# A change to a kernel

A Trainium2 kernel in Tile. Each change is traced through the code before it is run; then its result is given, and at the end why.

## The inputs

From the reference program:

~~~python
D_MODEL = 1024
BATCH = 1
SEQ = 256
DEPTH = 2
GRID_W = 64
CTX_LEN = 256
N_MIXERS = 4
MIX_RET, MIX_NAT, MIX_POOL, MIX_SWA = 0, 1, 2, 3
N_RET = len(range(MIX_RET, DEPTH, N_MIXERS))
N_NAT = len(range(MIX_NAT, DEPTH, N_MIXERS))
N_POOL = len(range(MIX_POOL, DEPTH, N_MIXERS))
N_SWA = len(range(MIX_SWA, DEPTH, N_MIXERS))
EPS = 1e-6
NEG_INF = -1e30
ROPE_BASE = 10000.0
FFN_HIDDEN = 2816
RET_HEADS = 4
RET_QK_DIM = D_MODEL // RET_HEADS
RET_V_DIM = 2 * RET_QK_DIM
RET_CHUNK = 128
NAT_HEADS = 16
NAT_HEAD_DIM = D_MODEL // NAT_HEADS
NAT_KH = 8
NAT_KW = 16
POOL_WINDOWS = (2, 4, 8, 16)
POOL_GROUPS = len(POOL_WINDOWS)
POOL_GROUP_DIM = D_MODEL // POOL_GROUPS
SWA_Q_HEADS = 16
SWA_KV_HEADS = 4
SWA_HEAD_DIM = D_MODEL // SWA_Q_HEADS
SWA_WINDOW = 128
SWA_BLOCK = 128
RMS_EPS = 1e-6
Q_BLOCK = 128
NEG_INF_2 = -1e30
T5_BUCKETS = 32
T5_MAX_EXACT = T5_BUCKETS // 2
T5_MAX_DISTANCE = 1024
DIFF_HEADS = 4
DIFF_HEAD_DIM = 64
MOBA_HEADS = 4
MOBA_HEAD_DIM = 128
def setup_inputs(seed=0):
    out = dict(first_inputs(seed))
    for name, value in second_inputs(seed + 1).items():
        if name != "x":
            out[name + "_2"] = value
    return out
def setup_inputs(seed=0):
    import zlib
    import numpy as np
    out = dict(_drawn_inputs(seed))
    spreads = {}
    factors = {'norm_g': 3.723,
     'ret_gn_g': 8.0,
     'nat_rpb': 8.0,
     'mla_q_norm_2': 5.756,
     'mla_kv_norm_2': 2.858}
    for name, (base, spread) in spreads.items():
        noise = np.random.default_rng([zlib.crc32(name.encode()), seed]).standard_normal(out[name].shape)
        drawn = base * np.exp(spread * noise) if base else spread * noise
        out[name] = jnp.asarray(drawn.astype(out[name].dtype))
    for name, factor in factors.items():
        out[name] = (out[name] * factor).astype(out[name].dtype)
    return out
~~~

## The kernel

This version passes the check below. Parts that the changes do not touch are left out, as marked.

~~~python
import math
from contextlib import ExitStack
from functools import partial
from types import SimpleNamespace
import numpy as np
import concourse.bass as bass
from concourse import mybir
F32 = mybir.dt.float32
F32R = mybir.dt.float32r
BF = mybir.dt.bfloat16
I32 = mybir.dt.int32
AF = mybir.ActivationFunctionType
OP = mybir.AluOpType
AX = mybir.AxisListType
D = 1024
NK = 8
FH = 22
# ... lines 18 to 30 left out
NOP = _Nop()
# ... lines 32 to 39 left out
class Pipe:
# ... lines 41 to 45 left out
    def add(self, stages):
# ... lines 47 to 58 left out
class Prog:
    def __init__(self, nc, tc, ctx, io, plan):
        self.io = io
        self.tc = tc
        self.rec = plan is None
        self.plan = [] if plan is None else plan
        if self.rec:
            self.nc = self.pinned = NOP
# ... lines 67 to 85 left out
        self.bg = []
# ... lines 87 to 89 left out
    def const(self, name, shape, dt=F32):
        if self.rec:
            return NOP
        return self.cpool.tile(shape, dt, name=name)
    def small(self, n, dt=F32):
        if self.rec:
            return NOP
        return self.sm.tile([128, n], dt, name=f"sm{n}")
    def psum(self):
        if self.rec:
            return NOP
        return self.pp.tile([128, 512], F32, name="ps")
    def slot(self, dt=F32):
        if self.rec:
            return NOP
        i = self.free_slots.pop(0)
        t = self.spool.tile([128, 512], dt, name=f"s{i}")
        self.where[id(t)] = (i, t)
        return t
    def rslot(self):
        return self.slot(F32R)
    def free(self, *ts):
        if self.rec:
            return
        for t in ts:
            i, _ = self.where.pop(id(t))
            self.free_slots.append(i)
    STAGE = 3
    SPLIT = 4
    def _dma_to(self, n):
        while self.ndma < min(n, len(self.plan)):
            ap, a, b, _ = self.plan[self.ndma]
            t = self.wst.tile([128, 1024], F32, name="wst")
# ... lines 123 to 126 left out
    def ensure(self, n):
        if self.rec:
            return
        n = min(self.nget + n, len(self.plan))
        while self.nsplit < n:
            i = self.nsplit
            if self.plan[i][3]:
# ... lines 134 to 136 left out
                self.ready[i] = self.staged.pop(i)
# ... lines 138 to 140 left out
            v = self.staged.pop(i)
            a, b = self.plan[i][1:3]
            h = self.wsp.tile([128, 1024], F32R, name="wh")
# ... lines 144 to 146 left out
            self.nc.scalar.activation(h, v, AF.Copy)
# ... lines 148 to 151 left out
    def get(self, ap, a, b, raw=False, ahead=2):
        if self.rec:
            self.plan.append((ap, a, b, raw))
            return (NOP, NOP)
        assert self.plan[self.nget][1:] == (a, b, raw), (self.nget, a, b)
        self.ensure(1 if raw else 1 + ahead)
        r = self.ready.pop(self.nget)
        self.nget += 1
        if self.bg and not raw and ahead:
            self.bg.pop(0)()
        return r
    def drain_bg(self):
        while self.bg:
            self.bg.pop(0)()
    def mm3(self, out, w, x, start, stop):
        mm = self.nc.tensor.matmul
        mm(out, w[0], x[0], start=start, stop=False)
        mm(out, w[0], x[1], start=False, stop=False)
        mm(out, w[1], x[0], start=False, stop=stop)
    def gemm(self, out, w, xs, k0=0, nk=None, first=True, last=True):
        nk = nk or len(xs)
        for i in range(nk):
            self.mm3(out, (w[0][:, i], w[1][:, i]), xs[k0 + i],
                     first and i == 0, last and i == nk - 1)
    def lead(self, src, halves, mm):
        for i, hv in enumerate(halves):
            src.stats(hv)
            src.bcast(hv)
            for k in range(NK):
                src.make(k, hv)
                if i + 1 < len(halves):
                    if k == 3:
                        src.stats(halves[i + 1])
                    if k == 5:
                        src.bcast(halves[i + 1])
                        src.make(0, halves[i + 1])
                mm(k, hv)
    def group(self, chunks, halves, src):
        accs = [self.psum() for _ in chunks]
        def mm(k, hv):
            _, a, b = hv
            hi, lo = src.x[k]
            for p, w in zip(accs, chunks):
                self.mm3(p[:, a:b], (w[0][:, k], w[1][:, k]), (hi[:, a:b], lo[:, a:b]), k == 0, k == NK - 1)
        self.lead(src, halves, mm)
        return src.x, accs
    def tail(self, halves, steps, src):
        for f in steps(halves[0]):
            f()
        s = steps(halves[1])
        for i, f in enumerate(s):
            f()
            if i == (0 if len(s) == 3 else 1):
                src.stats(halves[0])
            if i == (1 if len(s) == 3 else 2):
                src.bcast(halves[0])
                src.make(0, halves[0])
                src.make(1, halves[0])
    def split(self, hi, lo, src, scale=None):
        nc = self.nc
        if scale is None:
            nc.scalar.activation(hi, src, AF.Copy)
            nc.vector.tensor_sub(lo, src, hi.bitcast(F32))
        else:
            nc.scalar.activation(hi, src, AF.Copy, scale=scale)
            nc.vector.scalar_tensor_tensor(lo, src, scale, hi.bitcast(F32), op0=OP.mult, op1=OP.subtract)
    def st_add(self, src, a, b, last=False):
        nc = self.nc
        if self.acc is None:
            self.acc = self.slot()
            nc.scalar.activation(self.acc[:, a:b], src, AF.Square)
        else:
            sq = self.slot()
            nc.scalar.activation(sq[:, a:b], src, AF.Square)
            if last:
                self.acc_last = sq
            else:
                nc.vector.tensor_add(self.acc[:, a:b], self.acc[:, a:b], sq[:, a:b])
                self.free(sq)
    def pow_rstd(self, out, src, n, inv):
        self.nc.vector.tensor_scalar(out, src, inv, EPS, op0=OP.mult, op1=OP.add)
        self.nc.gpsimd.tensor_tensor(out, out, self.mhalf[:, :n], op=OP.pow)
    def st_rstd(self, a, b, last=True):
        nt = (b - a) // 128
        r = self.small(4)
        def sums(x):
            ps = self.psum()
            for t in range(nt):
                self.nc.tensor.matmul(ps[:, t:t + 1], x[:, a + t * 128:a + (t + 1) * 128], self.ones[:, :1],
                                      start=True, stop=True)
            return ps[:, :nt]
        if self.acc_last is None:
            self.pow_rstd(r[:, :nt], sums(self.acc), nt, 1.0 / D)
        else:
            e = self.small(4)
            self.nc.vector.tensor_scalar(e[:, :nt], sums(self.acc), 1.0 / D, EPS, op0=OP.mult, op1=OP.add)
            self.nc.vector.scalar_tensor_tensor(r[:, :nt], sums(self.acc_last), 1.0 / D, e[:, :nt],
                                                op0=OP.mult, op1=OP.add)
            self.nc.gpsimd.tensor_tensor(r[:, :nt], r[:, :nt], self.mhalf[:, :nt], op=OP.pow)
        if last:
            self.free(*[x for x in (self.acc, self.acc_last) if x is not None])
            self.acc = self.acc_last = None
        return r
    def bcast(self, r, nt):
        rb = self.psum()
        for t in range(nt):
            self.nc.tensor.matmul(rb[:, t * 128:(t + 1) * 128], r[:, t:t + 1].to_broadcast([128, 128]),
                                  self.ident, start=True, stop=True)
        return rb
    def ada(self, l, j, halves):
        prog, nc = self, self.nc
        T = halves[-1][2]
        class Src:
            def __init__(self):
                self.x = [None] * NK
                self.r, self.rb, self.done = {}, {}, set()
                self.tiles = []
            def stats(self, hv):
                v, a, b = hv
                if v not in self.r:
                    self.r[v] = prog.st_rstd(a, b, b == T)
            def bcast(self, hv):
                v, a, b = hv
                if v not in self.rb:
                    self.rb[v] = prog.bcast(self.r[v], (b - a) // 128)
            def make(self, k, hv):
                v, a, b = hv
                if (k, v) in self.done:
                    return
                self.done.add((k, v))
                if self.x[k] is None:
                    self.x[k] = prog.rslot(), prog.rslot()
                    self.tiles.extend(self.x[k])
                    self.x[k] = tuple(t[:, :T] for t in self.x[k])
                hi, lo = self.x[k]
                u = prog.slot()
                gs, sh = prog.mp(l, j, 1, k, v), prog.mp(l, j, 0, k, v)
                nc.vector.scalar_tensor_tensor(u[:, a:b], prog.h[k][:, a:b], gs, self.rb[v][:, :b - a],
                                               op0=OP.mult, op1=OP.mult)
                nc.scalar.activation(hi[:, a:b], u[:, a:b], AF.Identity, bias=sh)
                nc.vector.scalar_tensor_tensor(lo[:, a:b], u[:, a:b], sh, hi.bitcast(F32)[:, a:b],
                                               op0=OP.add, op1=OP.subtract)
                prog.free(u)
        return Src()
    def mp(self, l, j, kind, k, v):
        return self.P[l][:, 3 * j + kind, k, v:v + 1]
    def mod_tiles(self, l, group):
        j = group // 3
        nv = 2 if l == 0 or group in (0, 1, 2, 3, 4) else 1
        out = [(l, group, k, nv) for k in range(NK)]
        return out
    def queue_mod(self, groups, skip=0, params=True):
        if self.rec:
            return
        tiles = [x for l, g in groups for x in self.mod_tiles(l, g)][skip:]
        state = {"next": 0, "st": {}}
        def dma(n):
            while state["next"] < min(n, len(tiles)):
                l, g, k, nv = tiles[state["next"]]
                t = self.mst.tile([128, 1024], F32, name="mst")
                self.pinned.sync.dma_start(t, self.io["wm"][l, g * NK + k])
                state["st"][state["next"]] = t
                state["next"] += 1
        def one(i):
            def f():
                dma(i + 2)
                l, g, k, nv = tiles[i]
                t = state["st"].pop(i)
                for v in range(nv):
                    junk = self.junkp.tile([128, 1024], BF, name="junk")
                    self.pinned.vector.scalar_tensor_tensor(
                        junk, t, 1.0, self.sb[:, v], op0=OP.mult, op1=OP.mult,
                        accum_out=self.P[l][:, g, k, v:v + 1])
                if params and k == NK - 1:
                    self.mod_params(l, g, nv)
            return f
        self.bg += [one(i) for i in range(len(tiles))]
    def mod_params(self, l, g, nv):
        nc = self.nc
        p = self.P[l][:, g, :, :nv]
        nc.vector.tensor_add(p, p, self.bm[:, l, g, :].unsqueeze(2).to_broadcast([128, NK, nv]))
        j, kind = divmod(g, 3)
        if kind == 1:
            nc.vector.scalar_tensor_tensor(p, p, 1.0, self.ng[:, l, j, :].unsqueeze(2).to_broadcast([128, NK, nv]),
                                           op0=OP.add, op1=OP.mult)
        elif kind == 2 and j != 1:
            nc.vector.tensor_scalar(p, p, 0.5, None, op0=OP.mult)
    def ffn(self, l, f, j, halves, src, nxt, hook=None):
        nc, io = self.nc, self.io
        T = halves[-1][2]
        G = []
        def evac(a, b):
            s = self.slot()
            nc.scalar.activation(s[:, :T], a[:, :T], AF.Silu)
            nc.vector.tensor_mul(s[:, :T], s[:, :T], b[:, :T])
            if T == 512:
                hi, lo = self.rslot(), self.rslot()
                G.append((hi, lo))
                g = (hi, lo)
            else:
                t = self.rslot()
                G.append((t[:, :T], t[:, T:]))
                gt.append(t)
                g = G[-1]
# ... lines 356 to 366 stand in the diff
                p = self.psum()
                self.gemm(p[:, :T], w, xs)
                ab.append(p)
            evac(*ab)
            if T == 256 and m in hook:
                hook[m]()
        self.free(*src.tiles)
        parts = ((0, 8), (8, 8), (16, 6))
        for m in range(NK - 1 if T == 512 else NK):
            p = self.psum()
            for k0, n in parts:
                w = self.get(io["wout"][l, f, m, :, k0:k0 + n], n, 128)
                self.gemm(p[:, :T], w, G, k0, n, k0 == 0, k0 == 16)
            if m == NK - 1:
                self.ensure(3)
            self.residual(l, j, m, p, halves, True)
            if m == 1 and hook and T == 512:
                hook()
            if m >= 1 and T == 256:
                src = src2 = nxt() if m == 1 else src2
                for k in range(m + 1):
                    src.make(k)
        if T == 512:
            m = NK - 1
            ws = [self.get(io["wout"][l, f, m, :, k0:k0 + n], n, 128, ahead=0) for k0, n in parts]
            p = self.psum()
            def steps(hv):
                _, a, b = hv
                g = [(t[0][:, a:b], t[1][:, a:b]) for t in G]
                def step(w, k0, n):
                    def fn():
                        self.gemm(p[:, a:b], w, g, k0, n, k0 == 0, k0 == 16)
                        if k0 == 16:
                            self.residual(l, j, m, p, [hv], True)
# ... lines 401 to 403 left out
            self.tail(halves, steps, src)
# ... lines 405 to 410 left out
    def residual(self, l, j, m, p, halves, stats):
        for v, a, b in halves:
            self.nc.vector.scalar_tensor_tensor(self.h[m][:, a:b], p[:, a:b], self.mp(l, j, 2, m, v),
                                                self.h[m][:, a:b], op0=OP.mult, op1=OP.add)
        if stats:
            a, b = halves[0][1], halves[-1][2]
            self.st_add(self.h[m][:, a:b], a, b, m == NK - 1 and b - a == 256 and self.tail256)
    def ret_tables(self):
        nc, io = self.pinned, self.io
        d, z, s, t = (self.small(8) for _ in range(4)) if not self.rec else (NOP,) * 4
# ... lines 421 to 423 left out
        nc.gpsimd.dma_start(d, io["dec"].to_broadcast([128, 8]))
        nc.vector.memset(e, math.e)
        nc.vector.scalar_tensor_tensor(z, d, -1.0, d, op0=OP.mult, op1=OP.min)
        nc.gpsimd.tensor_tensor(z, e, z, op=OP.pow)
        nc.vector.tensor_scalar(s, z, 2.0, None, op0=OP.add)
# ... lines 429 to 432 left out
        for n in range(17, 0, -2):
            nc.vector.tensor_mul(t, t, z)
            nc.vector.tensor_scalar(t, t, 1.0 / n, None, op0=OP.add)
        nc.vector.tensor_mul(t, t, s)
        nc.vector.tensor_scalar(d, d, 0.0, None, op0=OP.min)
        nc.vector.scalar_tensor_tensor(lg, t, -2.0, d, op0=OP.mult, op1=OP.add)
        off, neg = self.const("lgoff", [128, 8]), self.const("lgneg", [128, 8])
        nc.vector.tensor_scalar(off, lg, 256.0, None, op0=OP.mult)
        nc.vector.tensor_scalar(neg, lg, -1.0, None, op0=OP.mult)
# ... lines 442 to 444 left out
        for h in range(4):
            f, b = slice(h, h + 1), slice(4 + h, 5 + h)
            row = []
            for jt in range(2):
                x = dif[:, jt * 256:jt * 256 + 256]
                tab, u = self.slot(), self.slot()
                nc.vector.tensor_scalar(u[:, :256], x, lg[:, f], None, op0=OP.mult)
                nc.vector.scalar_tensor_tensor(u[:, :256], x, neg[:, b], u[:, :256], op0=OP.mult, op1=OP.min)
# ... lines 453 to 457 left out
                row.append(tab)
            tabs.append(row)
        self.free(dif)
        self.tabs = tabs
    def ret(self, l, j, src, nxt):
        nc, io = self.nc, self.io
        HV = [(0, 0, 256), (1, 256, 512)]
# ... lines 465 to 470 left out
        H = [dict() for _ in range(4)]
        xs = None
        def rope(p1, p2, scale):
            out = []
            a, b, ta, tb = (self.slot() for _ in range(4))
            nc.scalar.activation(a, p1, AF.Copy, scale=scale)
            nc.scalar.activation(b, p2, AF.Copy, scale=scale)
# ... lines 478 to 483 left out
            for t in (a, b):
                hi, lo = self.rslot(), self.rslot()
# ... lines 486 to 489 left out
        def qk(h):
            nonlocal xs
            if xs is None:
                ch = [self.get(io["rqk"][i, h * 2 + n], NK, 128, ahead=0) for i in range(2) for n in range(2)]
                xs, ps = self.group(ch, HV, src)
            else:
                ps = []
                for i in range(2):
                    for n in range(2):
                        w = self.get(io["rqk"][i, h * 2 + n], NK, 128)
                        ps.append(self.psum())
                        self.gemm(ps[-1], w, xs)
# ... lines 502 to 506 left out
        def tokmajor(i, h):
            ps = [self.psum() for _ in range(4)]
            for c in range(4):
                w = self.get(io["rvg"][i, h, :, 2 * c:2 * c + 2], 2, 512)
                for n in range(2):
                    k = 2 * c + n
                    for t in range(4):
                        x = xs[k] if not self.rec else (NOP, NOP)
                        ts = slice(t * 128, t * 128 + 128)
                        self.mm3(ps[t], (x[0][:, ts], x[1][:, ts]), (w[0][:, n], w[1][:, n]), k == 0, k == NK - 1)
            return ps
        def v(h):
            H[h]["v"] = []
            for p in tokmajor(0, h):
                hi, lo = self.rslot(), self.rslot()
# ... lines 522 to 529 left out
        def scores(h):
            H[h]["a"] = []
            for jt in range(4):
# ... lines 533 to 535 left out
                for d in range(2):
                    kk, qq = H[h]["k"][d], H[h]["q"][d]
                    self.mm3(p[:, :n], (kk[0][:, js], kk[1][:, js]), (qq[0][:, :n], qq[1][:, :n]), d == 0, d == 1)
                tab = tabs[h][jt % 2] if not self.rec else NOP
                s, hi, lo = self.slot(), self.rslot(), self.rslot()
# ... lines 541 to 546 left out
        def o(h):
# ... lines 548 to 551 left out
            for it in range(4):
                p = self.psum()
                jts = range(4) if it < 2 else (2, 3)
                for n, jt in enumerate(jts):
                    A, V = H[h]["a"][jt], H[h]["v"][jt]
                    i = slice(it * 128, it * 128 + 128)
                    self.mm3(p, (A[0][:, i], A[1][:, i]), V, n == 0, n == len(jts) - 1)
# ... lines 559 to 563 left out
            for it in range(4):
                t = H[h]["g"][it] if not self.rec else NOP
                nc.vector.scalar_tensor_tensor(t, ps[it], mv[:, it, 0:1], t, op0=OP.subtract, op1=OP.mult)
                nc.scalar.activation(t, t, AF.Copy, scale=rs[:, it:it + 1])
# ... lines 568 to 570 left out
        def tr(h):
            H[h]["yT"] = []
            for d in range(4):
                p = self.psum()
                for it in range(4):
                    nc.tensor.transpose(p[:, it * 128:it * 128 + 128], H[h]["y"][it][:, d * 128:d * 128 + 128],
                                        self.ident)
                hi, lo = self.rslot(), self.rslot()
# ... lines 579 to 582 left out
        def out(h):
            def part(w, m, hv, stats):
                a, b = hv[0][1], hv[-1][2]
# ... lines 586 to 589 left out
                self.residual(l, j, m, p, hv, stats)
            for mp in range(4 if h < 3 else 2):
                w = self.get(io["rwo"][h, mp], 8, 128)
                for n in range(2):
                    part(w, 2 * mp + n, HV, h == 3)
            if h == 3:
                ws = [self.get(io["rwo"][h, mp], 8, 128, ahead=0) for mp in (2, 3)]
                self.ensure(2)
                nsrc.append(nxt())
                self.tail(HV, lambda hv: [partial(part, ws[m // 2 - 2], m, [hv], True) for m in range(4, NK)],
# ... lines 600 to 618 left out
    def nat(self, l, j, src, nxt):
        nc, io = self.nc, self.io
# ... lines 621 to 624 left out
        xs = src.x
        V = [[] for _ in range(4)]
        def vout(n, ps):
            for t in range(4):
                hi, lo = self.rslot(), self.rslot()
                self.split(hi, lo, ps[t])
                V[t].append((hi, lo))
        def vmm(ps, t, k, w, i):
            ts = slice(t * 128, t * 128 + 128)
            self.mm3(ps[t], (xs[k][0][:, ts], xs[k][1][:, ts]), (w[0][:, i], w[1][:, i]), k == 0, k == NK - 1)
        ps = [self.psum() for _ in range(4)]
        ws = [self.get(io["nv"][0, :, 2 * c:2 * c + 2], 2, 512, ahead=0) for c in range(4)]
        def mm(k, hv):
            for t in (0, 1) if hv[0] == 0 else (2, 3):
# ... lines 639 to 641 left out
        ps = [self.psum() for _ in range(4)]
        for c in range(4):
            w = self.get(io["nv"][1, :, 2 * c:2 * c + 2], 2, 512)
# ... lines 645 to 650 left out
        def proj_k(p):
            w = self.get(io["nqk"][1, p], NK, 128)
            a = self.psum()
            self.gemm(a, w, xs)
            hi, lo = self.rslot(), self.rslot()
# ... lines 656 to 766 left out
        nc, io = self.pinned, self.io
# ... lines 768 to 772 left out
        ps = self.psum()
# ... lines 774 to 862 left out
    def xplain(self, l, n, hsrc):
# ... lines 864 to 866 left out
        class Src:
            x = [None] * NK
            h = staticmethod(hsrc)
            def stats(self, hv):
                pass
            bcast = stats
            def make(self, k, hv):
                hsrc(k)
                g = prog.n2[:, l, n, k:k + 1]
                hi, lo = self.x[k] = prog.pair()
                h = prog.h[k][:, :256]
                nc.scalar.activation(hi, h, AF.Copy, scale=g)
                nc.vector.scalar_tensor_tensor(lo, h, g, hi.bitcast(F32), op0=OP.mult, op1=OP.subtract)
                prog.st_add(h, 0, 256)
# ... lines 881 to 885 left out
    def first_src(self):
        prog, nc = self, self.nc
        self.pairs = []
        class Src:
            x = [None] * NK
            acc = None
            def stats(self, hv):
                pass
            bcast = stats
            def make(self, k, hv=None):
                if self.x[k] is not None:
                    return
                g = prog.gp[:, k:k + 1]
                hi, lo = self.x[k] = prog.pair()
                h = prog.h[k][:, :256]
                nc.scalar.activation(hi, h, AF.Copy, scale=g)
                nc.vector.scalar_tensor_tensor(lo, h, g, hi.bitcast(F32), op0=OP.mult, op1=OP.subtract)
                q = prog.slot()
                nc.scalar.activation(q[:, :256], h, AF.Square, scale=prog.fg[:, k:k + 1])
                if self.acc is None:
                    self.acc = q
                else:
                    nc.vector.tensor_add(self.acc[:, :256], self.acc[:, :256], q[:, :256])
                    prog.free(q)
# ... lines 910 to 923 left out
            def settle(self):
                rb = prog.bcast(self.r1, 2)
# ... lines 926 to 929 left out
    def rms_rows(self, r):
        rb = self.bcast(r, 2)
# ... lines 932 to 934 left out
    def post(self, l, n, Y):
        nc = self.nc
        r = self.st_rstd(0, 256)
        rb = self.bcast(r, 2)
# ... lines 939 to 945 left out
    def block2(self, l, src):
        nc, io = self.nc, self.io
        ch = [self.get(io["w2"][l, m], NK, 128, ahead=0) for m in range(4)]
        xs, acc = self.group(ch, [(0, 0, 256)], src)
        xtiles, self.pairs = self.pairs, []
        r = src.rstd()
        rb = None
# ... lines 953 to 1036 left out
        def mla_q(c):
# ... lines 1038 to 1040 left out
            for h4 in range(4):
# ... lines 1042 to 1046 left out
                t = self.rslot()
# ... lines 1048 to 1050 left out
        def mla_k():
            w = self.get(io["ukn"][l], 8, 128)
            x, e = QK["ckv"], QK["kpe"]
            for h in range(8):
                p = self.psum()
                self.mm3(p[:, :256], (w[0][:, h], w[1][:, h]), (x[:, :256], x[:, 256:]), True, False)
                nc.tensor.matmul(p[:, :256], self.mx, e[:, :256], start=False, stop=False)
                nc.tensor.matmul(p[:, :256], self.mx, e[:, 256:], start=False, stop=True)
                t = self.rslot()
                self.split(t[:, :256], t[:, 256:], p[:, :256])
                QK[f"mk{h}"] = t
        def mla_v():
            w = self.get(io["ukv"][l], 1, 512)
            x = QK["ckv"]
            QK["mv"] = []
            for t in range(2):
# ... lines 1067 to 1069 left out
                self.mm3(p, (x[:, ts], x[:, tl]), (w[0][:, 0], w[1][:, 0]), True, True)
                hi, lo = self.rslot(), self.rslot()
# ... lines 1072 to 1075 left out
        def softmax(ps, bias, sc, es):
            s, sm = self.slot(), self.small(8)
            for o, n, a, b in ((0, 128, 0, 128), (128, 256, 256, 0)):
                nc.vector.scalar_tensor_tensor(s[:, o:o + n], ps[:, a:a + n], sc, bias[:, b:b + n],
                                               op0=OP.mult, op1=OP.add)
            for i, (o, n) in enumerate(((0, 128), (128, 256))):
                nc.vector.tensor_reduce(sm[:, i:i + 1], s[:, o:o + n], axis=AX.X, op=OP.max, negate=True)
            if es != 1.0:
                nc.vector.tensor_scalar(sm[:, 0:2], sm[:, 0:2], es, None, op0=OP.mult)
            for i, (o, n) in enumerate(((0, 128), (128, 256))):
# ... lines 1086 to 1089 left out
        def transposed(s):
            p = self.psum()
            tr = nc.tensor.transpose
            tr(p[:, 0:128], s[:, 0:128], self.ident)
            tr(p[:, 128:256], s[:, 128:256], self.ident)
            tr(p[:, 384:512], s[:, 256:384], self.ident)
            hi, lo = self.rslot(), self.rslot()
# ... lines 1097 to 1101 left out
        def scores(q, k):
            p = self.psum()
            for qt in range(2):
                a = qt * 128
                self.mm3(p[:, qt * 256:qt * 256 + 256], (q[:, a:a + 128], q[:, 256 + a:384 + a]),
                         (k[:, :256], k[:, 256:]), True, True)
            return p
        def pv(out, v, c, t):
            for kt in range(2):
                vv = v[kt] if not self.rec else (NOP, NOP)
                q = slice(256 * kt, 256 * kt + 256)
                self.mm3(out, (vv[0][:, c], vv[1][:, c]), (t[0][:, q], t[1][:, q]), kt == 0, kt == 1)
        def diff(h):
            u = {}
            def S():
# ... lines 1117 to 1122 left out
                if self.rec:
                    q = []
                nc.vector.tensor_scalar(m2[:, 6:8], m2[:, 4:6], self.neglam[:, l:l + 1], None, op0=OP.mult)
                for i, (a, b) in enumerate(((0, 128), (128, 384))):
                    nc.vector.tensor_scalar(s1[:, a:b], s1[:, a:b], m1[:, 4 + i:5 + i], None, op0=OP.mult)
                    nc.vector.scalar_tensor_tensor(s1[:, a:b], s2[:, a:b], m2[:, 6 + i:7 + i], s1[:, a:b],
                                                   op0=OP.mult, op1=OP.add)
# ... lines 1130 to 1134 left out
            def V():
# ... lines 1136 to 1139 left out
                nc.scalar.activation(o[:, :256], p[:, :256], AF.Copy)
# ... lines 1141 to 1150 left out
            def B():
                p = self.bcast(u["r"], 2)
                o = u["o"]
                nc.vector.scalar_tensor_tensor(o[:, :256], o[:, :256], self.sv[:, l, 0:1], p[:, :256],
                                               op0=OP.mult, op1=OP.mult)
                t = self.rslot()
# ... lines 1157 to 1160 left out
        def norm_p(s, sm):
            for i, (a, b) in enumerate(((0, 128), (128, 384))):
                nc.vector.tensor_scalar(s[:, a:b], s[:, a:b], sm[:, 4 + i:5 + i], None, op0=OP.mult)
        def moba(h):
# ... lines 1165 to 1175 left out
            def V():
# ... lines 1177 to 1179 left out
                t = self.rslot()
# ... lines 1181 to 1184 left out
        def mla(h):
# ... lines 1186 to 1196 left out
            def V():
# ... lines 1198 to 1202 left out
                if i:
                    t = self.rslot()
# ... lines 1205 to 1210 left out
        def gate(i):
# ... lines 1212 to 1215 left out
            o = s[:, 256 * (i % 2):256 * (i % 2) + 256] if not self.rec else NOP
            nc.vector.tensor_mul(o, p[:, :256], rb[:, :256])
# ... lines 1218 to 1223 left out
        rb = self.rms_rows(r)
# ... lines 1225 to 1245 left out
        self.free(*xtiles, rb)
# ... lines 1247 to 1251 left out
        for mp in range(4):
            ps = []
            for b in range(3):
                w = self.get(io["wbr"][l, b, mp], 8, 128)
# ... lines 1256 to 1260 left out
            for b in range(3):
                g = GT[b * 4 + mp] if not self.rec else NOP
                nc.vector.scalar_tensor_tensor(g, g, 1.0, ps[b], op0=OP.add, op1=OP.mult)
            g = [GT[b * 4 + mp] if not self.rec else NOP for b in range(3)]
            nc.vector.tensor_add(g[0], g[0], g[1])
            nc.vector.tensor_add(g[0], g[0], g[2])
            hi, lo = self.rslot(), self.rslot()
            nc.scalar.activation(hi, g[0], AF.Copy, scale=0.5)
            nc.vector.scalar_tensor_tensor(lo, g[0], 0.5, hi.bitcast(F32), op0=OP.mult, op1=OP.subtract)
# ... lines 1270 to 1276 left out
    def outs(self, W, parts, X):
        nc = self.nc
        Y = []
        for m in range(NK):
            p = self.psum()
            for i, (k0, n) in enumerate(parts):
                w = self.get(W[m, :, k0:k0 + n], n, 128)
# ... lines 1284 to 1289 left out
            nc.scalar.activation(y, p[:, :256], AF.Copy)
            self.st_add(p[:, :256], 0, 256, m == NK - 1)
        return Y
    def mlp2(self, l, src):
        nc, io = self.nc, self.io
        ch = [self.get(io["wup"][l, m], NK, 128, ahead=0) for m in range(4)]
        xs, acc = self.group(ch, [(0, 0, 256)], src)
# ... lines 1297 to 1299 left out
        def evac(p):
            v, t = self.slot(), self.rslot()
            nc.vector.scalar_tensor_tensor(v[:, :256], p[:, :256], 0.0, rb[:, :256], op0=OP.max, op1=OP.mult)
            nc.scalar.activation(t[:, :256], v[:, :256], AF.Square)
            nc.gpsimd.tensor_mul(v[:, 256:], v[:, :256], v[:, :256])
            nc.vector.tensor_sub(t[:, 256:], v[:, 256:], t.bitcast(F32)[:, :256])
            self.free(v)
            ut.append(t)
            U.append((t[:, :256], t[:, 256:]))
        for m in range(4, 32):
            w = self.get(io["wup"][l, m], NK, 128)
            p = self.psum()
            self.gemm(p[:, :256], w, xs)
            if m == 4:
                rb = self.rms_rows(r)
                for a in acc:
                    evac(a)
            evac(p)
        self.free(*xt, rb)
        Y = self.outs(io["wdn"][l], [(k, 8) for k in (0, 8, 16, 24)], U)
        self.free(*ut)
        return self.xplain(l + 1, 0, self.post(l, 3, Y))
    def start(self):
        nc, io = self.nc, self.io
        c = self.const
        cr = [self.slot() for _ in range(4)]
        for i in range(4):
            nc.sync.dma_start(cr[i][:1, :], io["cb"][:, i // 2, 512 * (i % 2):512 * (i % 2) + 512])
        sp = c("sp", [128, NK, 2])
        nc.sync.dma_start(sp, io["cp"])
        self.ident = c("ident", [128, 128])
        self.ones = c("ones", [128, 2])
        self.mhalf = c("mhalf", [128, 8])
# ... lines 1333 to 1340 stand in the diff
            for i in range(2):
                ps = self.psum()
                nc.tensor.matmul(ps, self.ones[:1, :1].to_broadcast([1, 128]), cr[2 * v + i][:1, :],
                                 start=True, stop=True)
# ... lines 1345 to 1382 stand in the diff
        L = [(0, 0, 256)]
        self.start()
        self.queue_mod([(0, g) for g in (2, 3, 4, 5, 6, 7, 8)])
        ada = lambda l, j, hv: (lambda: self.ada(l, j, hv))
        src = ada(0, 0, LC)()
        src = self.ffn(0, 0, 0, LC, src, ada(0, 1, LC), self.ret_tables)
        if stop == "ffn0":
            return self.dump()
        self.drain_bg()
        self.queue_mod([(1, g) for g in (0, 1, 2, 3, 4, 5, 6, 7, 8)])
        src = self.ret(0, 1, src, ada(0, 2, LC))
        if stop == "ret":
            return self.dump()
        src = self.ffn(0, 1, 2, LC, src, ada(1, 0, LC))
        if stop == "ffn1":
            return self.dump()
        src = self.ffn(1, 0, 0, LC, src, ada(1, 1, LC))
        if stop == "ffn2":
            return self.dump()
        self.drain_bg()
        self.tail256 = True
        src = self.nat(1, 1, src, ada(1, 2, L))
        if stop == "nat":
            return self.dump()
        src = self.ffn(1, 1, 2, L, src, self.first_src, {4: self.prep2, 16: self.prep2_bias})
        if stop == "ffn3":
            return self.dump()
        nl = 1 if stop == "s0" else 2
        for l in range(nl):
            src = self.mlp2(l, self.block2(l, src))
        for k in range(NK):
            src.h(k)
            nc.sync.dma_start(io["out"][:, k], self.h[k][:, :256])
    def dump(self):
        self.drain_bg()
        if not self.rec:
            for k in range(NK):
                self.nc.sync.dma_start(self.io["out"][:, k], self.h[k])
def layout(inputs):
    f = lambda a: np.ascontiguousarray(a)
    g = {k: np.asarray(v) for k, v in inputs.items()}
    o = {}
    h = np.concatenate([g["x"][0], g["ctx"][0]], 0)
    o["hx"] = f(h.T.reshape(NK, 128, 512).transpose(1, 0, 2))
    c2 = np.stack([g["c"][0], g["c_ctx"]])
    o["cb"] = f(c2[None])
    o["cp"] = f(c2.reshape(2, NK, 128).transpose(2, 1, 0))
    o["anti"] = np.ascontiguousarray(np.eye(128, dtype=np.float32)[::-1])
    o["ident"] = np.eye(128, dtype=np.float32)
# ... lines 1432 to 1438 stand in the diff
    o["win"] = tiles(g["ffn_w_in"], NK)
    o["wout"] = tiles(g["ffn_w_out"], FH)
    w = tiles(g["ret_w_in"][0][:, :2048], NK)
    o["rqk"] = w.reshape(2, 8, 128, NK, 128)
    w = g["ret_w_in"][0][:, 2048:].reshape(NK, 128, 2, 4, 512)
    o["rvg"] = f(w.transpose(2, 3, 1, 0, 4))
    w = g["ret_w_out"][0].reshape(4, 4, 128, 4, 2, 128)
    o["rwo"] = f(w.transpose(0, 3, 2, 4, 1, 5).reshape(4, 4, 128, 8, 128))
    o["gn"] = f(g["ret_gn_g"][0].reshape(16, 128).T)
    o["dec"] = f(np.concatenate([g["ret_decay_f"][0], g["ret_decay_b"][0]])[None])
    i = np.arange(256, dtype=np.float32)
    o["dif"] = f((i[None, :] - i[:, None]).reshape(2, 128, 256).transpose(1, 0, 2))
    inv = np.float32(10000.0) ** (-np.arange(0, 256, 2, dtype=np.float32) / np.float32(256))
    ang = (inv[:, None] * i[None, :]).astype(np.float32).astype(np.float64)
    o["rope"] = f(np.stack([np.cos(ang), np.sin(ang)], 1).astype(np.float32))
    w = g["nat_w_qkv"][0]
    o["nqk"] = tiles(w[:, :2048], NK).reshape(2, 8, 128, NK, 128)
    o["nv"] = f(w[:, 2048:].reshape(NK, 128, 2, 512).transpose(2, 1, 0, 3))
    o["nwo"] = tiles(g["nat_w_o"][0], NK)
    c0 = np.clip(np.arange(64) - 8, 0, 48)
    cc = np.arange(64)
    inw = (cc[None] >= c0[:, None]) & (cc[None] < c0[:, None] + 16)
    m = np.where(inw, 0.0, NEG).astype(np.float32)
    rel = np.clip(cc[None] - cc[:, None] + 15, 0, 30)
    rows = (5 - np.arange(2))[:, None] + np.arange(6)[None]
    b = g["nat_rpb"][0][:, rows[:, None, :, None], rel[None, :, None, :]]
    b = np.where(inw[None, None, :, None, :], b, np.float32(0))
    o["rpb"] = f(b.reshape(16, 128, 384))
    o["natmask"] = f(np.concatenate([m, m], 0))
# ... lines 1468 to 1470 left out
    big = 16 + (np.log(np.maximum(n, 1).astype(np.float32) / np.float32(16)) / np.float32(math.log(64.0))
                * np.float32(16)).astype(np.int32)
    b = np.where(n < 16, n, np.minimum(big, 31))
    o["hot"] = f((np.arange(32)[:, None] == b[None]).astype(np.float32))
    o["relmask"] = np.where(d < 0, NEG, 0.0).astype(np.float32)[None]
    q, k = np.arange(128)[:, None], np.arange(256)[None]
    o["tri"] = f(np.where(k > 128 + q, NEG, 0.0).astype(np.float32))
    o["pos"] = f(g["positions_2"]).astype(np.int32, copy=False).reshape(1, 256)
    iv = (10000.0 ** (-np.arange(16, dtype=np.float32) * np.float32(2.0) / np.float32(32))).astype(np.float32)
    rc = np.zeros((128, 4), np.float32)
# ... lines 1481 to 1486 left out
    o["lam"] = f(g["diff_lambda_2"].reshape(1, 512))
    cv = lambda a: a.reshape(2, NK, 128).transpose(2, 0, 1)
    o["n2"] = f(np.stack([cv(g[n + "_2"]) for n in
                          ("norm_mix_pre", "norm_mix_post", "norm_mlp_pre", "norm_mlp_post")], 2))
    o["fg"] = f(g["final_norm_g"].reshape(NK, 128).T)
    o["sv"] = f(np.concatenate([g["diff_subln_2"][None], g["mla_q_norm_2"].reshape(2, 2, 128).transpose(1, 0, 2),
                                g["mla_kv_norm_2"][None]], 0).transpose(2, 1, 0))
    m = np.arange(128)
    o["mx"] = f(((m[:, None] >= 64) & (m[None] >= 64) & (m[:, None] % 32 == m[None] % 32)).astype(np.float32))
    w = g["w_in_2"]
    kpe = w[:, :, 3456:3488]
    z = np.zeros((2, 1024, 64), np.float32)
    kt = np.concatenate([z, kpe, kpe[..., 16:], kpe[..., :16]], -1)
    fm = np.concatenate([w[..., 3072:3456], kt, w[..., 0:1024], w[..., 1536:2560], w[..., 3488:]], -1)
    o["w2"] = tiles(fm, NK)
    v = np.stack([w[..., 1024:1536], w[..., 2560:3072]], 1)
    o["w2v"] = f(v.reshape(2, 2, NK, 128, 512).transpose(0, 1, 3, 2, 4))
    uq = g["mla_w_uq_2"].reshape(2, 256, 8, 96)
    uq = np.concatenate([uq, uq[..., 80:96], uq[..., 64:80]], -1)
    o["uq"] = f(uq.reshape(2, 2, 128, 8, 128).transpose(0, 2, 3, 1, 4).reshape(2, 128, 16, 128))
    kv = g["mla_w_ukv_2"].reshape(2, 128, 8, 128)
    o["ukn"] = f(np.concatenate([kv[..., :64], np.zeros_like(kv[..., 64:])], -1))
    o["ukv"] = f(kv[..., 64:].reshape(2, 128, 1, 512))
    w = g["w_branch_2"].reshape(2, 3, 4, 128, 4, 2, 128)
    o["wbr"] = f(w.transpose(0, 1, 4, 3, 5, 2, 6).reshape(2, 3, 4, 128, 8, 128))
# ... lines 1512 to 1515 left out
def build(nc, tc, ctx, io, stop=None):
# ... lines 1517 to 1520 left out
def kernel(**inputs):
# ... lines 1522 to 1525 left out
    arrays, io = {}, {}
    for name, a in layout(inputs).items():
        arrays["in_" + name] = a
        io[name] = nc.dram_tensor("in_" + name, a.shape, mybir.dt.from_np(a.dtype), kind="ExternalInput").ap()
# ... lines 1530 to 1534 left out
    return np.ascontiguousarray(got.transpose(2, 1, 0).reshape(1, 256, 1024))
~~~

## The check

Each version is built for the chip and then run in the instruction-level simulator with its race detector on. The run must end, and the outputs must be finite and agree with the reference within bounds. A version can fail by a data race, a semaphore race, a deadlock, NaN or inf, wrong values, a read of memory that it has not written, or a refusal by the build. The simulator fills memory that was never written with NaN and refuses most reads of bytes that still belong to an earlier tile. Tile gives a tile its slot at its first write; tiles of one tag take their slots in the order in which the code first writes them, while other ready work may be reordered; a deadlock over slots is found when the kernel is built.

## Change 1, to the kernel above

~~~diff
--- before.py
+++ after.py
@@ -356,11 +356,14 @@
             self.split(g[0], g[1], s[:, :T])
             self.free(s)
         gt = []
-        ch = [self.get(io["win"][l, f, m + 22 * ab], NK, 128, ahead=0) for m in range(2) for ab in range(2)]
-        xs, accs = self.group(ch, halves, src)
-        evac(*accs[:2])
-        evac(*accs[2:])
-        for m in range(2, FH):
+        if (l, f) == (0, 0):
+            xs, accs = self.first_group(halves, src)
+        else:
+            ch = [self.get(io["win"][l, f, m + 22 * ab], NK, 128, ahead=0) for m in range(2) for ab in range(2)]
+            xs, accs = self.group(ch, halves, src)
+        for i in range(0, len(accs), 2):
+            evac(*accs[i:i + 2])
+        for m in range(len(accs) // 2, FH):
             ab = []
             for h in range(2):
                 w = self.get(io["win"][l, f, m + 22 * h], NK, 128)
@@ -1333,8 +1336,6 @@
         nc.vector.memset(self.ones, 1.0)
         nc.vector.memset(self.mhalf, -0.5)
         self.h = [self.slot() for _ in range(NK)]
-        for k in range(NK):
-            nc.sync.dma_start(self.h[k], io["hx"][:, k])
         nc.scalar.activation(sp, sp, AF.Silu)
         self.sb = c("sb", [128, 2, 1024])
         for v in range(2):
@@ -1345,38 +1346,68 @@
                 nc.scalar.activation(self.sb[:, v, 512 * i:512 * i + 512], ps, AF.Silu)
         self.free(*cr)
         self.P = [c(f"P{l}", [128, 9, NK, 2]) for l in range(2)]
-        self.queue_mod([(0, 1)], 4, False)
-        row = [self.slot() for _ in range(3)]
+        s4, sel = self.rslot(), self.slot()
+        s4v = s4[:, :32].rearrange("p (k v) -> p k v", v=4)
+        nc.scalar.activation(s4v[:, :, :2], sp, AF.Copy)
+        nc.vector.tensor_sub(s4v[:, :, 2:], sp, s4v[:, :, :2].bitcast(F32))
+        self.mod_block(0, sp, None)
+        nc.gpsimd.dma_start(self.ident, io["ident"])
+        nc.gpsimd.dma_start(sel[:4, :2], io["sel"])
+        self.ng = c("ng", [128, 2, 3, NK])
+        nc.gpsimd.dma_start(self.ng, io["ng"])
+        self.bm = c("bm", [128, 2, 9, NK])
+        nc.gpsimd.dma_start(self.bm, io["bm"])
+        for k in range(NK):
+            nc.sync.dma_start(self.h[k], io["hx"][:, k])
+        for k in range(NK):
+            self.st_add(self.h[k], 0, 512)
+        self.mod_rows(0, 2, self.ident)
+        self.s4, self.s4v, self.sel = s4, s4v, sel
+    def mod_block(self, n, s, s4):
+        nc, io = self.nc, self.io
+        ps = self.psum()
+        for q in range(4):
+            w = self.get(io["wms"][n, :, 2 * q:2 * q + 2], 2, 512, raw=s4 is None, ahead=0)
+            for i in range(2):
+                k = 2 * q + i
+                if s4 is None:
+                    nc.tensor.matmul(ps[:2, :], s[:, k], w[:, i] if not self.rec else NOP, start=k == 0, stop=k == NK - 1)
+                else:
+                    nc.tensor.matmul(ps[:4, :], s4[:, k], w[0][:, i], start=k == 0, stop=False)
+                    nc.tensor.matmul(ps[:4, :], s4[:, k], w[1][:, i], start=False, stop=k == NK - 1)
+        self.row, self.rowp = self.slot(), ps
+    def mod_rows(self, n, nr, sel):
+        nc = self.nc
+        row, ps = self.row, self.rowp
+        nc.scalar.activation(row[:nr, :], ps[:nr, :], AF.Copy)
         pt = self.psum()
-        for n in range(3):
-            ps = self.psum()
-            for q in range(4):
-                w = self.get(io["wms"][n, :, 2 * q:2 * q + 2], 2, 512, raw=True)
-                for i in range(2):
-                    k = 2 * q + i
-                    nc.tensor.matmul(ps[:2, :], sp[:, k], w[:, i], start=k == 0, stop=k == NK - 1) \
-                        if not self.rec else None
-                if (4 * n + q) % 3 == 1 and self.bg:
-                    self.bg.pop(0)()
-                if n == 0 and q == 1:
-                    nc.gpsimd.dma_start(self.ident, io["ident"])
-                    self.ng = c("ng", [128, 2, 3, NK])
-                    nc.gpsimd.dma_start(self.ng, io["ng"])
-                    self.bm = c("bm", [128, 2, 9, NK])
-                    nc.gpsimd.dma_start(self.bm, io["bm"])
-                if n == 1 and q == 0:
-                    for k in range(NK):
-                        self.st_add(self.h[k], 0, 512)
-            nc.scalar.activation(row[n][:2, :], ps[:2, :], AF.Copy)
-            for k in range(4):
-                o = 8 * n + 2 * k
-                nc.tensor.matmul(pt[:, o:o + 2], row[n][:2, k * 128:(k + 1) * 128], self.ident[:2, :2],
-                                 start=True, stop=True)
-        nc.vector.tensor_copy(self.P[0][:, 0].rearrange("p a b -> p (a b)"), pt[:, :16])
-        nc.vector.tensor_copy(self.P[0][:, 1, :4].rearrange("p a b -> p (a b)"), pt[:, 16:24])
-        self.mod_params(0, 0, 2)
-        self.mod_params(0, 1, 2)
-        self.free(*row)
+        for i in range(4):
+            nc.tensor.matmul(pt[:, 2 * i:2 * i + 2], row[:nr, i * 128:(i + 1) * 128], sel[:nr, :2],
+                             start=True, stop=True)
+        p = self.P[0][:, :2, 2 * n:2 * n + 2, :]
+        pt = pt[:, :8].rearrange("p (a b c) -> p a b c", a=2, b=2)
+        nc.vector.tensor_add(p, pt, self.bm[:, 0, :2, 2 * n:2 * n + 2].unsqueeze(3).to_broadcast([128, 2, 2, 2]))
+        p = p[:, 1]
+        nc.vector.scalar_tensor_tensor(p, p, 1.0, self.ng[:, 0, 0, 2 * n:2 * n + 2].unsqueeze(2).to_broadcast([128, 2, 2]),
+                                       op0=OP.add, op1=OP.mult)
+        self.free(row)
+    def first_group(self, halves, src):
+        accs = [self.psum() for _ in range(6)]
+        for hv in halves:
+            src.stats(hv)
+        for hv in halves:
+            src.bcast(hv)
+        for k in range(NK):
+            for hv in halves:
+                src.make(k, hv)
+            w = self.get(self.io["wfirst"][k], 6, 128, ahead=0)
+            for i, p in enumerate(accs):
+                self.mm3(p, (w[0][:, i], w[1][:, i]), src.x[k], k == 0, k == NK - 1)
+            if k % 2 == 0 and k < NK - 2:
+                self.mod_block(k // 2 + 1, None, self.s4v)
+                self.mod_rows(k // 2 + 1, 4, self.sel)
+        self.free(self.s4, self.sel)
+        return src.x, accs
     def run(self, stop=None):
         nc, io = self.nc, self.io
         LC = [(0, 0, 256), (1, 256, 512)]
@@ -1432,7 +1463,11 @@
     o["ng"] = f(g["norm_g"].reshape(2, 3, NK, 128).transpose(3, 0, 1, 2))
     o["bm"] = f(g["b_mod"].reshape(2, 9, NK, 128).transpose(3, 0, 1, 2))
     wm = g["w_mod"]
-    o["wms"] = f(wm[0][:, :1536].reshape(NK, 128, 3, 512).transpose(2, 1, 0, 3))
+    w = wm[0][:, :2048].reshape(NK, 128, 2, 4, 256)
+    o["wms"] = f(w.transpose(3, 1, 0, 2, 4).reshape(4, 128, NK, 512))
+    w = g["ffn_w_in"][0, 0].reshape(NK, 128, 2, 22, 128)[:, :, :, :3]
+    o["wfirst"] = f(w.transpose(0, 1, 3, 2, 4).reshape(NK, 128, 6, 128))
+    o["sel"] = np.concatenate([np.eye(2, dtype=np.float32)] * 2)
     o["wm"] = f(wm.transpose(0, 2, 1).reshape(2, 72, 128, 1024))
     col = lambda w, nk: w.reshape(w.shape[:-2] + (nk, 128, w.shape[-1] // 128, 128))
     tiles = lambda w, nk: f(np.moveaxis(col(w, nk), (-4, -3, -2, -1), (-2, -3, -4, -1)))
~~~

### Trace

1. The diff, hunk by hunk.
 - `ffn`: for (l, f) == (0, 0) the four-accumulator `group` gives way to `first_group`. The evacuation loop takes pairs and m starts at `len(accs) // 2`, which is 3.
 - `start`, first part: the `hx` loads move later.
 - `start`, second part: `queue_mod([(0, 1)], 4, False)` and the three-row loop go. `s4`, `sel`, `mod_block(0)` and `mod_rows(0)` come in.
 - New `mod_block` (one PSUM tile of tag `ps`, one slot), `mod_rows` (another `ps` tile) and `first_group` (six `ps` tiles).
 - `layout`: `wms` reshaped to four blocks; `wfirst` and `sel` added.

2. Layout against use. `wms` reshapes 2048 columns as (2, 4, 256) and transposes to (block, partition, K-tile, 2·256). Block n therefore holds shift columns 256n..256n+255, then scale columns of the same range. In `mod_rows`, row chunk i goes to `pt[:, 2i:2i+2]`. Viewed as (a, b, c), a is shift or scale, b is K-tile 2n or 2n+1, and c is the condition. The destination `self.P[0][:, :2, 2 * n:2 * n + 2, :]` matches. Four blocks cover k 0..7, which replaces the removed background tiles for scale k 4..7. `wfirst` orders six chunks as (gate 0, 1, 2, value 0, 1, 2) or interleaved? The slice is (NK, 128, 2, 3, 128), and the transpose (0, 1, 3, 2, 4) gives m outer and gate/value inner, so `accs[i:i + 2]` is a proper pair. This closes.

3. Four-row form. `s4v[:, :, :2]` is the rounded part of `sp` and `s4v[:, :, 2:]` the remainder. A matmul with `s4[:, k]`, four columns, gives rows hi0, hi1, lo0, lo1. Against `w[0]` and `w[1]`, summed through `sel` (two stacked identities), this is the full product. `mod_rows` is called with nr = 4 for these blocks and nr = 2 with `self.ident` for block 0. `sel[:4, :2]` is loaded by DMA before its use, and `ident` likewise. The values are right.

4. Operand legality. The add reads `pt` from PSUM and `bm` from SBUF, one PSUM input, as the Trainium skill's PSUM page requires. The row copy goes PSUM to SBUF on ScalarE. The GpSimd instructions added are DMAs into SBUF only. A six-chunk weight is 768 columns, inside the 1024-column staging tile. `mod_block(0)` takes a raw weight and a float32 `sp`, as the removed loop did with the same shapes. In the recording pass `w[:, i]` is guarded. This closes.

5. Reads moved or renamed. `st_add(self.h[k], 0, 512)` follows the moved `hx` loads in the code, and Tile derives the wait from the tile accesses. `make(k, hv)` reads P for K-tile k. k = 0, 1 come from `mod_rows(0)` in `start`; k = 2, 3 from `mod_rows(1)` issued after k = 0; k = 4, 5 after k = 2; k = 6, 7 after k = 4. The condition `k % 2 == 0 and k < NK - 2` gives k = 0, 2, 4 and hence blocks 1, 2, 3. Each value is written earlier in the code than its reader.

6. PSUM banks. `psum()` always returns a `[128, 512]` float32 tile: 512 · 4 = 2048 bytes, a whole bank. The Trainium skill's PSUM page gives 8 banks of 2 KiB per partition, so tag `ps` can have at most eight slots, whatever the omitted pool line says.
 How many are live inside `first_group`? A slot is taken at first write, so the six `self.psum()` calls take nothing yet.
 - `src.stats(hv)` for both halves: one `ps` tile each, consumed by `pow_rstd`, then releasable.
 - `src.bcast(hv)` for both halves: `self.rb[v] = prog.bcast(...)` stores the PSUM tile itself. `bcast` returns `rb = self.psum()` with no copy to SBUF. Two slots are taken, for v = 0 and v = 1.
 - k = 0: `make(0, hv)` reads both `rb` tiles. Then `mm3(p, ...)` over all six accumulators makes their first writes: six more slots. Live: 2 + 6 = 8.

7. Next at k = 0: `self.mod_block(1, None, self.s4v)` calls `ps = self.psum()` and its first matmul writes `ps[:4, :]`. This is a ninth live tile. Can one of the eight be released first?
 - Accumulators: each is written again at k = 1..7 and read by `evac`, after `first_group` returns. No release comes before k = 7.
 - `rb[0]` and `rb[1]`: `make` reads `self.rb[v][:, :b - a]` at every k up to 7. Their release needs `make(7, hv)`.
 - `make(7, hv)` reads `prog.mp(l, j, 1, 7, v)`, which `mod_rows(3)` writes from `pt`, itself fed by the row of `mod_block(3)`. That block comes after `mod_block(1)` in first-write order on tag `ps`.
 So the ninth tile waits on a release that needs the ninth tile.

8. Could reordering break the cycle? Tiles of one tag get first writes in code order: `rb` pair, six accumulators, then the `ps` of `mod_block(1)`. Moving `make(1)` and the k = 1 matmuls forward frees nothing. `make(2)` already needs `mod_rows(1)`, hence the blocked `ps`. Could `mod_block(1)` reuse the `stats` banks? Those had to be free already for the eight: the earlier tiles are gone and all eight slots hold the two `rb` and six accumulators. No order helps.

9. Comparison with the count before the change. `group` held four accumulators and two `rb`, six in all, with room for two transient tiles. The new function also needs two transient tiles (`ps`, and `pt` while `ps` is read by the row copy), but with six accumulators. The need is nine at least, ten at the peak, against eight.

10. Remaining places. SBUF slots: sixteen `x` tiles, eight `h`, `s4`, `sel`, a row and a temporary stay far under the 44 tiles of `G` plus `h` that the same function later holds. `self.free(self.s4, self.sel)` comes after the last use. The evacuation in pairs and m from 3 cover all 22 chunks.

11. Weighing. Layout, values, operands and write order close. The PSUM slot cycle at k = 0 is certain on every schedule and is met when the slots are assigned, before any simulation. The forecast is a deadlock over `ps` slots, found at the build.

Verdict before the run: it deadlocks (chance of passing: 4 in 100).

### Result

The version deadlocked.

~~~text
DeadlockException: Deadlock detected!
Tile ps_251 (needed by I-258, InstMatmult from kernel.py::1376) is waiting for a slot of tag 'ps' (without tag= or offset=, a tile's tag is its name) of pool 'psum' (bufs=8); all of that tag's slots are held by ps_187, ps_188, ps_189, ps_190, ps_191, ps_192, ps_205, ps_208.
Tile wh_311 (needed by I-313, InstActivation from kernel.py::147) is waiting for a slot of tag 'wh' (without tag= or offset=, a tile's tag is its name) of pool 'wsp' (bufs=4); all of that tag's slots are held by wh_252, wh_262, wh_272, wh_282.
Tile wst_315 (needed by I-316, InstDMACopy from kernel.py::124) is waiting for a slot of tag 'wst' (without tag= or offset=, a tile's tag is its name) of pool 'wst' (bufs=3); all of that tag's slots are held by wst_266, wst_276, wst_286.
If the tiles on a line above must be live at the same time, raise bufs= for their tag or give some of them another tag.
  line 1566, in kernel: with tile.TileContext(nc) as tc, ExitStack() as ctx:
~~~

## Trying a fix

Steps 6 and 7 found this: `ps_251`, first written in `mod_block`, waits while two broadcast tiles and six accumulators hold all 8 slots of `ps`. The `wh_311` and `wst_315` waits follow from it. A repair must release both broadcasts early; an SBUF copy keeps six accumulators.

~~~diff
--- before.py
+++ after.py
@@ -1396,6 +1396,10 @@
         for hv in halves:
             src.stats(hv)
+        rb = self.slot()
         for hv in halves:
             src.bcast(hv)
+            v, a, b = hv
+            self.nc.vector.tensor_copy(rb[:, a:b], src.rb[v][:, :b - a])
+            src.rb[v] = rb[:, a:b]
         for k in range(NK):
             for hv in halves:
@@ -1407,5 +1411,5 @@
                 self.mod_block(k // 2 + 1, None, self.s4v)
                 self.mod_rows(k // 2 + 1, 4, self.sel)
-        self.free(self.s4, self.sel)
+        self.free(self.s4, self.sel, rb)
         return src.x, accs
     def run(self, stop=None):
~~~

Each broadcast bank is released after its copy, before the first modulation block. Six accumulators, `ps` and `pt` then make exactly eight, and each later block reuses the banks that the row copy and the parameter add release. One more SBUF slot is held, in a phase with few others, and freed after the last `make`. The new risk is a race or value fault that the deadlock hid; layout and operand order were recounted and agree, so passing is likely. Chance of passing: 87 in 100.

The patched version passed the check.

The run confirms that early release of the broadcast banks ends the slot deadlock, and shows no second fault in the simulator; the patched version was not run on a chip. The patch cures the fault and keeps the change; it costs two copies and an SBUF slot.

"must release both broadcasts early" is false: one shared bank, `self.bcast(self.st_rstd(0, 512), 4)`, would by the same count also fit: it, six accumulators and one transient tile make eight. "exactly eight" overstates: `pt` follows the last read of `ps`, so seven suffice.

## Why change 1 failed

Every tile of a tag that is still to be read or written keeps its slot, and a later tile's first write must not be needed for the release it waits on. The limit is in the message, and in the Trainium skill's PSUM page as eight banks; the lifetimes come from the code. Before change 1, `group` held four accumulators and two `rb` tiles, and the three modulation blocks of that version ran in `start`, outside it.

On a chip. The build stops while the instructions are being ordered, so no program exists and nothing reaches a chip.

The trace in hindsight. The forecast was right. Steps 6 to 8 decided it, and they hold.

Step 9 is false in "ten at the peak" and in "two transient tiles (`ps`, and `pt` while `ps` is read by the row copy)". The first write of `pt` is a matmul that reads `row`, so it follows the copy, which is the last read of `ps`. One transient slot at a time suffices: nine is the least that works with both `rb` tiles kept in PSUM. The patched version, which keeps neither there after its copies, needs seven.

The number of SBUF slots stands in left-out lines, but step 10 does not need it: it compares with the 44 tiles of `G` that `evac` takes later in the same function. The result settles the doubt over the pool line, `bufs=8`.

To carry over. When a change widens an accumulator group or moves other PSUM work inside its loop, count the tiles of the shared tag live at that work's first write, including broadcast tiles kept in PSUM, and check whether any release depends on that same work.
